# A change to a kernel

A Trainium2 kernel in raw Bass. Each change is traced through the code before it is run; then its result is given, and at the end why.

## The inputs

From the reference program:

~~~python
D_MODEL = 2048
BATCH = 1
SEQ = 256
DEPTH = 1
PLE_DIM = 256
EPS = 1e-6
SSM_EXPAND = 2
D_INNER = SSM_EXPAND * D_MODEL
SSM_HEAD_DIM = 64
SSM_HEADS = D_INNER // SSM_HEAD_DIM
SSM_GROUPS = 8
HEADS_PER_GROUP = SSM_HEADS // SSM_GROUPS
D_STATE = 128
CONV_WIDTH = 4
CHUNK = 128
CONV_DIM = D_INNER + 2 * SSM_GROUPS * D_STATE
D_POOL = D_MODEL
POOL_WINDOWS = (2, 4, 8, 16)
POOL_GROUPS = len(POOL_WINDOWS)
POOL_GROUP_DIM = D_POOL // POOL_GROUPS
D_FF = ((8 * D_MODEL // 3 + 255) // 256) * 256
IN_PROJ_DIM = D_INNER + CONV_DIM + SSM_HEADS + D_POOL + 2 * D_MODEL
kernel_name = "hybrid_ssd_pool_gated_block"
_drawn_inputs = setup_inputs
def setup_inputs(seed: int = 0) -> dict:
    key = jax.random.key(seed)
    ks = jax.random.split(key, 24)
    f32 = jnp.float32
    def nrm(k, shape, scale):
        return jax.random.normal(k, shape, f32) * scale
    def gain(k, shape):
        return 1.0 + 0.1 * jax.random.normal(k, shape, f32)
    dt0 = jnp.exp(jax.random.uniform(ks[5], (DEPTH, SSM_HEADS), f32, math.log(1e-3), math.log(1e-1)))
    dt_bias = dt0 + jnp.log(-jnp.expm1(-dt0))
    a_log = jnp.log(jax.random.uniform(ks[6], (DEPTH, SSM_HEADS), f32, 1.0, 16.0))
    return {
        "x": nrm(ks[0], (BATCH, SEQ, D_MODEL), 1.0),
        "p": nrm(ks[1], (DEPTH, BATCH, SEQ, PLE_DIM), 1.0),
        "w_in": nrm(ks[2], (DEPTH, D_MODEL, IN_PROJ_DIM), D_MODEL ** -0.5),
        "conv_w": nrm(ks[3], (DEPTH, CONV_WIDTH, CONV_DIM), CONV_WIDTH ** -0.5),
        "conv_b": nrm(ks[4], (DEPTH, CONV_DIM), 0.02),
        "dt_bias": dt_bias,
        "a_log": a_log,
        "d_skip": gain(ks[7], (DEPTH, SSM_HEADS)),
        "ssm_norm_g": gain(ks[8], (DEPTH, D_INNER)),
        "w_ssm_out": nrm(ks[9], (DEPTH, D_INNER, D_MODEL), D_INNER ** -0.5),
        "w_pool_grp": nrm(ks[10], (DEPTH, POOL_GROUPS, POOL_GROUP_DIM, POOL_GROUP_DIM), POOL_GROUP_DIM ** -0.5),
        "pool_scale": gain(ks[11], (DEPTH, D_POOL)),
        "w_pool_out": nrm(ks[12], (DEPTH, D_POOL, D_MODEL), D_POOL ** -0.5),
        "w_mix_out": nrm(ks[13], (DEPTH, D_MODEL, D_MODEL), D_MODEL ** -0.5),
        "g_pre_mix": gain(ks[14], (DEPTH, D_MODEL)),
        "g_post_mix": gain(ks[15], (DEPTH, D_MODEL)),
        "g_pre_ffn": gain(ks[16], (DEPTH, D_MODEL)),
        "g_post_ffn": gain(ks[17], (DEPTH, D_MODEL)),
        "w_ffn_in": nrm(ks[18], (DEPTH, D_MODEL, 2 * D_FF), D_MODEL ** -0.5),
        "w_ffn_out": nrm(ks[19], (DEPTH, D_FF, D_MODEL), D_FF ** -0.5),
        "w_ple_proj": nrm(ks[20], (DEPTH, PLE_DIM, D_MODEL), PLE_DIM ** -0.5),
        "w_ple_gate": nrm(ks[21], (DEPTH, D_MODEL, D_MODEL), D_MODEL ** -0.5),
    }
def setup_inputs(seed=0):
    import zlib
    import numpy as np
    out = dict(_drawn_inputs(seed))
    spreads = {}
    factors = {'conv_b': 3.431}
    for name, (base, spread) in spreads.items():
        noise = np.random.default_rng([zlib.crc32(name.encode()), seed]).standard_normal(out[name].shape)
        drawn = base * np.exp(spread * noise) if base else spread * noise
        out[name] = __import__('jax').numpy.asarray(drawn.astype(out[name].dtype))
    for name, factor in factors.items():
        out[name] = (out[name] * factor).astype(out[name].dtype)
    return out
~~~

## The kernel

This version passes the check below. Parts that the changes do not touch are left out, as marked.

~~~python
from contextlib import ExitStack
import numpy as np
import concourse.bass as bass
from concourse import mybir
from concourse.bass import ds
F32 = mybir.dt.float32
F32R = mybir.dt.float32r
ACT = mybir.ActivationFunctionType
ALU = mybir.AluOpType
AX = mybir.AxisListType
P = 128
T = 256
D = 2048
DI = 4096
GROUPS, HEADS, HD = 8, 8, 64
NH = GROUPS * HEADS
CH = 128
CONV = DI + 2 * GROUPS * CH
TAPS = 4
FF = 5632
PLE = 256
EPS = 1e-6
WINDOWS = (2, 4, 8, 16)
CW = 512
NB = CW // P
KB = D // P
NQ = D // CW
# ... lines 28 to 30 left out
RING = 4
Q_B0 = 0
Q_DT = Q_B0 + 2
Q_BC = Q_DT - 1
Q_SSD = Q_BC + 4 * 2
Q_POOL = Q_SSD + GROUPS * 4
Q_PO = Q_POOL + 2 * 5
Q_SO = Q_PO + NQ * 4
Q_MIX = Q_SO + NQ * 6
Q_FF = Q_MIX + NQ * 2
NFF = FF // CW
Q_FO = Q_FF + NFF * 4
FO_UNITS = FF // (2 * P)
Q_PP = Q_FO + NQ * FO_UNITS // 4
Q_PG = Q_PP + 1
C_BC = 0
C_SSD = C_BC + 4
C_POOL = C_SSD + 2 * GROUPS
C_PO = C_POOL + 8
C_SO = C_PO + 2 * NQ
C_MIX = C_SO + 2 * NQ
C_FF = C_MIX + NQ
C_FO = C_FF + 2 * NFF
C_PP = C_FO + NQ
C_PG = C_PP + NQ
V_PRE_MIX, V_POST_MIX, V_PRE_FFN, V_POST_FFN, V_POOL, V_SSM = 0, KB, 2 * KB, 3 * KB, 4 * KB, 5 * KB
N_VECS = 5 * KB + DI // P
NCB = CONV // P
RMS_X, RMS_MIX, RMS_X1, RMS_F = range(4)
SQ_ADDED = {RMS_X: 0, RMS_MIX: 2, RMS_F: 4}
SQ_USED = {RMS_X: 0, RMS_MIX: 2, RMS_X1: 4, RMS_F: 8, None: 10}
SQ_DONE = {RMS_X: 2, RMS_MIX: 4, RMS_X1: 8, RMS_F: 10}
PIECES = KB // 2
DT_STEPS = 12
CONV_STEPS = NB * TAPS
Y_STEPS = NB + 3
POOL_STEPS = NB + 4
def windows_of(sums, m):
    return sums[:, :, 16 - WINDOWS[m]:16 - WINDOWS[m] + T]
class Chain:
    def __init__(self, engine, sem, done=0):
        self.engine, self.sem, self.start, self.n = engine, sem, done, 0
    def step(self, instruction):
        instruction.then_inc(self.sem, 1)
        self.n += 1
        return self.n
    def wait(self, n=None):
        self.engine.wait_ge(self.sem, self.start + (self.n if n is None else n))
def build(nc, x, p, w_in, conv_w, conv_b, dt_bias, a_log, d_skip, ssm_norm_g, w_ssm_out,
          w_pool_grp, pool_scale, w_pool_out, w_mix_out, g_pre_mix, g_post_mix,
# ... lines 81 to 86 left out
    cum_dram = nc.dram_tensor("cum_scratch", (NH, T), F32, kind="Internal").ap()
    xT_dram = nc.dram_tensor("xT_scratch", (P, KB, T), F32, kind="Internal").ap()
    SBUF0 = (nc.sbuf_base + 63) // 64 * 64
    def place(name, shape, dt, kb):
        return nc.alloc_sbuf_tensor_at(name, [P] + shape, dt, offset=SBUF0 + int(kb * 1024)).ap()
# ... lines 92 to 107 left out
    decay = place("decay", [HEADS, T], F32, 112)
# ... lines 109 to 112 left out
    xdt = place("xdt", [2, HEADS, HD], F32, 136)
    xend = place("xend", [HEADS, HD], F32, 140)
    state = place("state", [HEADS * HD], F32, 142)
    yg = place("yg", [NB, T], F32, 144)
    ecum = place("ecum", [NB, CH], F32, 148)
    bn = place("bn", [CH], F32, 150)
    cbm = place("cbm", [2, CH], F32, 150.5)
    ysum = place("ysum", [T], F32, 151.5)
    yrstd = place("yrstd", [T], F32, 152.5)
    mask = place("mask", [CH], F32, 153.5)
    cwb = place("cwb", [(TAPS + 1) * NCB], F32, 154)
    tok_dt = place("tok_dt", [2, NH], F32, 155)
    tok_cum = place("tok_cum", [2, NH], F32, 155.5)
    skip = place("skip", [DI // P], F32, 156)
    to_end = place("to_end", [HEADS], F32, 156.25)
    b_own = place("b_own", [T], F32, 156.5)
    yp_hi, yp_lo = place("yp_hi", [KB, T], F32R, 96), place("yp_lo", [KB, T], F32R, 112)
    uraw = place("uraw", [NB, T], F32, 128)
    csum = place("csum", [NB, 16 + T], F32, 132)
    ypf = place("ypf", [NB, T], F32, 136.25)
    pool_hi = [place(f"pool_hi{m}", [NB, T], F32R, kb) for m, kb in enumerate((104, 108, 140.25, 144.25))]
    pool_lo = [place(f"pool_lo{m}", [NB, T], F32R, kb) for m, kb in enumerate((120, 124, 148.25, 152.25))]
    mpool = place("mpool", [KB, T], F32, 128)
    gate = place("gate", [NB, T], F32, 144)
    prod = place("prod", [NB, T], F32, 148)
# ... lines 138 to 170 left out
    with ctx:
        acc = [ctx.enter_context(nc.psum_tensor(f"acc{i}", [P, NB, T], F32)) for i in range(2)]
        bank4 = ctx.enter_context(nc.psum_tensor("bank4", [P, 512], F32))
        bank5 = ctx.enter_context(nc.psum_tensor("bank5", [P, 512], F32))
        pair = ctx.enter_context(nc.psum_tensor("pair", [P, NB, T], F32))
        def sem(name):
            return ctx.enter_context(nc.semaphore(name))
# ... lines 178 to 183 left out
        vec_landed, consts = sem("vec_landed"), sem("consts")
        vecs_t, vecs_ready = sem("vecs_t"), sem("vecs_ready")
        xt_done, xT_stored = sem("xt_done"), sem("xT_stored")
        sq_ready, sq_added, sq_used = sem("sq_ready"), sem("sq_added"), sem("sq_used")
        sq_half, std_ready, rstd_ready = sem("sq_half"), sem("std_ready"), sem("rstd_ready")
        fam = {n: (sem(n + "_f"), sem(n + "_h"), sem(n + "_l"))
               for n in ("op_h", "op_y", "op_pool", "op_yp", "op_m", "op_ff", "op_x2", "op_p")}
        dt_done, dt_steps, dt_exp, dt_log = sem("dt_done"), sem("dt_steps"), sem("dt_exp"), sem("dt_log")
        tok_done, tok_ready, cum_stored, cum_landed = (sem("tok_done"), sem("tok_ready"),
                                                       sem("cum_stored"), sem("cum_landed"))
        conv_acc, conv_tanh, conv_out = sem("conv_acc"), sem("conv_tanh"), sem("conv_out")
        cb_done, cb_taken, bn_taken, b_ready = sem("cb_done"), sem("cb_taken"), sem("bn_taken"), sem("b_ready")
        end_ready, seg_ready, decay_ready, w_ready = sem("end_ready"), sem("seg_ready"), sem("decay_ready"), sem("w_ready")
        xtr_done, xdt_ready, xend_ready = sem("xtr_done"), sem("xdt_ready"), sem("xend_ready")
        state_done, state_ready, y_done = sem("state_done"), sem("state_ready"), sem("y_done")
        y_steps, y_gated, ysq_ready, ysum_ready = sem("y_steps"), sem("y_gated"), sem("ysq_ready"), sem("ysum_ready")
        yss_done, ystd_ready, yrstd_ready = sem("yss_done"), sem("ystd_ready"), sem("yrstd_ready")
        pool_steps, merged = sem("pool_steps"), sem("merged")
        xT_landed, res_steps = sem("xT_landed"), sem("res_steps")
        x1_ready = sem("x1_ready")
        p_landed, pt_done = sem("p_landed"), sem("pt_done")
        gtanh_ready, gg_ready = sem("gtanh_ready"), sem("gg_ready")
        last_gate, rows_late = sem("last_gate"), sem("rows_late")
        o_steps, o_ready = sem("o_steps"), sem("o_ready")
        ot_done, rows_ready, out_stored = sem("ot_done"), sem("rows_ready"), sem("out_stored")
        block = ctx.enter_context(nc.Block())
        @block.sync
        def _(sp):
            def unit(q, k, src, cols=CW):
                u = 4 * q + k
                if not (isinstance(u, int) and u < RING):
                    sp.wait_ge(w_lo_done, u - RING + 1)
                dst = w_raw[:, k % RING, :, :].rearrange("p a n -> p (a n)")[:, 0:src.shape[1] * cols]
                sp.dma_start(dst.rearrange("p (k n) -> p k n", n=cols), src).then_inc(w_landed[k % RING], 16)
            def chunk(q, k0, w, col, blocks, row0=0, after=None):
                for k in range(blocks // 2):
                    r = row0 + 2 * P * k
                    unit(q, k0 + k, w[r:r + 2 * P, ds(col, CW)].rearrange("(k p) n -> p k n", p=P))
                    if after:
                        after(k)
            for j in range(NQ):
                sp.dma_start(x_in[:, :, ds(CW * j, CW)], x_rows[:, :, ds(CW * j, CW)]).then_inc(x_landed[j], 16)
            at = 0
            for v in (g_pre_mix, g_post_mix, g_pre_ffn, g_post_ffn, pool_scale, ssm_norm_g):
# ... lines 228 to 233 left out
            sp.dma_start(vrow[0:NCB, 3, :], conv_b[0].rearrange("(b c) -> b c", c=P)).then_inc(vec_landed, 16)
            sp.dma_start(head_col[0:NH, 0:1], dt_bias[0].rearrange("(h a) -> h a", a=1)).then_inc(vec_landed, 16)
            sp.dma_start(head_col[0:NH, 1:2], a_log[0].rearrange("(h a) -> h a", a=1)).then_inc(vec_landed, 16)
            sp.dma_start(dsk_row[:, :], d_skip.to_broadcast([P, NH])).then_inc(vec_landed, 16)
            chunk(Q_B0, 0, w_in, XBC0 + DI, KB)
            for k in range(4):
# ... lines 240 to 242 left out
            def group(up, first):
                g, q = up - 1, Q_SSD - 4 + 4 * up
                chunk(q, 0, w_in, XBC0 - CW + CW * up, KB)
                def decays(k):
                    if k == 6:
                        if first:
                            sp.wait_ge(cum_stored, 16)
                        else:
                            sp.wait_ge(y_done, g)
                            sp.wait_ge(y_gated, g)
                        rows = cum_dram[ds(HEADS * g, HEADS), :]
                        sp.dma_start(decay[:, :, :], rows.unsqueeze(0).to_broadcast([P, HEADS, T])).then_inc(cum_landed, 16)
                        for half in range(2):
                            odd = rows.rearrange("(b h) t -> h b t", h=2)[half:half + 1, :, CH:T]
                            sp.dma_start(ecum[HD * half:HD * half + HD, :, :],
                                         odd.to_broadcast([HD, NB, CH])).then_inc(cum_landed, 16)
                chunk(q, 8, w_in, CW * up + (Z0 - CW), KB, after=decays)
            group(1, True)
# ... lines 261 to 266 left out
            def gated(q, gate_col, w, up, blocks):
                chunk(q, 0, w_in, gate_col - CW + CW * up, KB)
                chunk(q, 8, w, CW * up - CW, blocks)
# ... lines 270 to 312 left out
        N_CONSTS = 4 + sum(WINDOWS) + 2
        @block.tensor
        def _(pe):
            def mm(o, l, r, first, last=True):
                return nc.tensor.matmul(o, lhsT=l, rhs=r, start=first, stop=last, skip_group_check=True)
            def turn(o, i, rows=P):
                return nc.tensor.transpose(o, i, ident[0:rows, 0:rows])
            def unit_products(q, k0, k, blocks, hi, lo, accum, columns):
                s = (k0 + k) % RING
                for a in range(2):
                    b = 2 * k + a
                    for n in columns:
                        o = accum[:, n, :]
                        wh = w_hi[:, s, a, P * n:P * n + P]
                        wl = w_lo[:, s, a, P * n:P * n + P]
                        mm(o, wh, hi[:, b, :], b == 0 and n % 2 == 0, False)
                        mm(o, wh, lo[:, b, :], False, False)
                        last = mm(o, wl, hi[:, b, :], False, b == blocks - 1)
                return last
# ... lines 332 to 349 left out
            def means(o, squares, first, last):
                for n in range(NB):
                    done = mm(o, mean_w[:, :], squares[:, n, :], first and n == 0, last and n == NB - 1)
                done.then_inc(sq_used, 1)
            def three_quarters(stage, squares):
                pe.wait_ge(sq_added, SQ_ADDED[stage] + 2)
                means(ss, squares, True, False)
            def last_quarter(stage, squares):
                pe.wait_ge(sq_ready, NQ * stage + NQ)
                means(ss, squares, False, True)
# ... lines 360 to 377 left out
            def by_token(k):
                if k == 1:
                    pe.wait_ge(dt_steps, DT_STEPS)
                    for i, t in enumerate((dt_T, cum_T)):
                        for a in range(2):
                            last = turn(bank5[:, P * i + NH * a:P * i + NH * a + NH],
                                        t[0:NH, P * a:P * a + P], NH)
                    last.then_inc(tok_done, 1)
# ... lines 386 to 401 left out
            def scan_turns(p_):
                pe.wait_ge(conv_out, 5 + p_)
                pe.wait_ge(cb_taken, p_ + 1)
                pe.wait_ge(bn_taken, p_ + 1)
                for i, bank in enumerate((bank4, bank5)):
                    for n in range(NB):
                        last = turn(bank[:, P * n:P * n + P], xs[:, n, CH * i:CH * i + CH])
                last.then_inc(xtr_done, 1)
            def intra(p_, i):
                for r in range(HEADS):
                    half, n = r % 2, r // 2
                    last = mm(pair[HD * half:HD * half + HD, n, CH * i:CH * i + CH],
                              xdt[:, i, r, :], decay[:, r, CH * i:CH * i + CH], True)
                return last
            def scan_first(p_):
                pe.wait_ge(xdt_ready, 2 * p_ + 2)
                pe.wait_ge(w_ready, p_ + 1)
                intra(p_, 0)
                pe.wait_ge(xend_ready, p_ + 1)
                mm(bank4[:, :], bn[:, :], xend[:, :, :].rearrange("p h d -> p (h d)"), True).then_inc(state_done, 1)
            def scan_second(p_):
                intra(p_, 1)
                pe.wait_ge(state_ready, p_ + 1)
                for n in range(NB):
                    last = mm(bank5[:, CH * n:CH * n + CH], state[:, P * n:P * n + P],
                              bc[:, ds(GROUPS + p_, 1), CH:T].rearrange("p a t -> p (a t)"), True)
                last.then_inc(y_done, 1)
            def y_squares(p_):
                pe.wait_ge(ysum_ready, p_ + 1)
                mm(pair[:, 0, :], mean_w[:, :], ysum[:, :], True).then_inc(yss_done, 1)
            def bc_products(g, first):
                pe.wait_ge(b_ready, g + 1)
                if not first:
                    pe.wait_ge(state_ready, g)
                    pe.wait_ge(y_gated, g)
                for i in range(2):
                    tokens = slice(CH * i, CH * i + CH)
                    mm(bank4[:, tokens], b_own[:, tokens],
                       bc[:, ds(GROUPS + g, 1), tokens].rearrange("p a t -> p (a t)"), True)
                turn(bank5[:, 0:CH], b_own[:, 0:CH]).then_inc(cb_done, 1)
            def group(g, c, q, own, lag):
                p_ = g - 1
                def a_side(k):
                    if lag:
                        if k == 0:
                            scan_turns(p_)
                        if k == 3:
                            scan_first(p_)
                        if k == 5:
                            scan_second(p_)
                def b_side(k):
                    if lag and k == 3:
                        y_squares(p_)
                    if own and k == 4:
                        bc_products(g, not lag)
                product(c, q, 0, KB, h_hi, h_lo, acc[0], after=a_side)
                product(c + 1, q, 8, KB, h_hi, h_lo, acc[1], after=b_side)
# ... lines 459 to 466 left out
            def yp_quarter(k):
                pe.wait_ge(fam["op_yp"][2], k // 2 + 1)
# ... lines 469 to 486 left out
            def x1_squares(k):
                if k in (2, 4, 6, 7):
                    j = (k - 1) // 2
                    pe.wait_ge(sq_ready, NQ * RMS_X1 + j + 1)
                    means(bank5[:, 0:T], sq1[:, j % 2], j == 0, j == NQ - 1)
                if k == 7:
                    pe.wait_ge(p_landed, 16)
                    for n in range(2):
                        for a in range(2):
                            last = turn(pair[:, n, P * a:P * a + P], p_in[:, a, P * n:P * n + P])
                    last.then_inc(pt_done, 1)
# ... lines 498 to 513 left out
            def rows_out(j):
                pe.wait_ge(o_ready, j + 1)
                if not (isinstance(j, int) and j == 0):
                    pe.wait_ge(rows_ready, j)
                for a in range(2):
                    for n in range(NB):
                        last = turn(pair[:, 2 * a:2 * a + 2, :].rearrange("p b t -> p (b t)")[:, P * n:P * n + P],
                                    o_T[:, n, P * a:P * a + P])
                last.then_inc(ot_done, 1)
# ... lines 523 to 534 left out
        def _(act):
            def f(o, i, fn=ACT.Copy, **kw):
                return nc.scalar.activation(o, i, fn, **kw)
            def hi_units(q, k0, n, after=None, cols=2 * CW):
                for k in range(k0, k0 + n):
                    u = 4 * q + k
                    act.wait_ge(w_landed[k % RING], 16 * (q + k // RING) + 16)
                    if not (isinstance(u, int) and u < RING):
                        act.wait_ge(unit_used, u - RING + 1)
                    src = w_raw[:, k % RING, :, :].rearrange("p a n -> p (a n)")[:, 0:cols]
                    dst = w_hi[:, k % RING, :, :].rearrange("p a n -> p (a n)")[:, 0:cols]
                    f(dst, src).then_inc(w_hi_done, 1)
                    if after:
                        after(k - k0)
            def hi_part(name, n, o, i):
                act.wait_ge(fam[name][0], n)
                f(o, i).then_inc(fam[name][1], 1)
            def summed(q, k_end):
                act.wait_ge(unit_used, 4 * q + k_end)
            def root(stage, o, mean, eps):
                act.wait_ge(sq_used, SQ_DONE[stage])
                f(o, mean, ACT.Sqrt, bias=eps).then_inc(std_ready, 1)
            for j in range(NQ):
                act.wait_ge(xt_done, j + 1)
# ... lines 559 to 562 left out
                if j == 2:
                    act.wait_ge(vecs_t, 1)
                    f(vecs[:, 0:V_SSM], bank5[:, 0:V_SSM])
                    f(vecs[:, V_SSM:N_VECS], bank5[:, V_SSM:N_VECS], scale=0.5)
                    f(cwb[:, :], bank5[:, N_VECS:N_VECS + (TAPS + 1) * NCB], scale=0.5).then_inc(vecs_ready, 1)
            act.wait_ge(sq_ready, NQ)
            act.dma_start(xT_dram, xT0[:, :, :]).then_inc(xT_stored, 16)
# ... lines 570 to 575 left out
            hi_units(Q_DT, 0, 4, cols=CW)
            f(head_col[0:NH, 2:3], head_col[0:NH, 1:2], ACT.Exp).then_inc(dt_exp, 1)
            def conv_take(n, q, k_end, accum):
                summed(q, k_end)
                if not (isinstance(n, int) and n == 0):
                    act.wait_ge(conv_out, n)
                f(xraw[:, :, :], accum[:, :, :]).then_inc(acc_taken, 1)
            def conv_tanhs(n):
                act.wait_ge(conv_acc, CONV_STEPS * (n + 1))
                f(xraw[:, :, :], xs[:, :, :], ACT.Tanh).then_inc(conv_tanh, 1)
            def softplus(c, k):
                if c == 1 and k == 4:
                    act.wait_ge(dt_steps, 2)
                    f(dt_e[0:NH, :], dt_r[0:NH, :], ACT.Exp, scale=-1.0).then_inc(dt_exp, 1)
                if c == 1 and k == 5:
                    act.wait_ge(dt_steps, 3)
                    f(dt_ln[0:NH, :], dt_u[0:NH, :], ACT.Ln).then_inc(dt_log, 1)
                if c == 2 and k == 1:
                    act.wait_ge(dt_steps, DT_STEPS)
                    act.dma_start(cum_dram, cum_T[0:NH, :]).then_inc(cum_stored, 16)
            for c in range(1, 4):
                def conv_before(k):
                    softplus(c, k)
                    if k == 3:
                        conv_take(c - 1, Q_BC + 2 * c, 0, acc[(c - 1) % 2])
                    if k == 7:
                        conv_tanhs(c - 1)
                hi_units(Q_BC + 2 * c, 0, 8, after=conv_before)
            def scan_part(k, p_, q):
                if k == 0:
                    act.wait_ge(cb_done, p_ + 1)
                    f(bn[:, :], bank5[:, 0:CH]).then_inc(bn_taken, 1)
                if k == 1:
                    act.wait_ge(cum_landed, 48 * (p_ + 1))
                    act.wait_ge(seg_ready, 2 * p_ + 1)
                    f(to_end[:, :], to_end[:, :], ACT.Exp)
                    f(decay[:, :, CH:T], decay[:, :, CH:T], ACT.Exp)
                if k == 2:
                    act.wait_ge(seg_ready, 2 * p_ + 2)
                    f(ecum[:, :, :], ecum[:, :, :], ACT.Exp)
                    f(decay[:, :, 0:CH], decay[:, :, 0:CH], ACT.Exp).then_inc(decay_ready, 1)
                if k == 3:
                    summed(q, 0)
                    f(zraw[:, :, :], acc[1][:, :, :])
                    f(ztanh[:, :, :], acc[1][:, :, :], ACT.Tanh, scale=0.5).then_inc(acc_taken, 1)
                if k == 7:
                    act.wait_ge(state_done, p_ + 1)
                    f(state[:, :], bank4[:, :]).then_inc(state_ready, 1)
                if k == 11:
                    act.wait_ge(y_gated, p_ + 1)
                    f(ztanh[:, :, :], yg[:, :, :], ACT.Square).then_inc(ysq_ready, 1)
                if k == 14:
                    act.wait_ge(yss_done, p_ + 1)
                    f(yrstd[:, :], pair[:, 0, :], ACT.Sqrt, bias=EPS).then_inc(ystd_ready, 1)
                if k == 15:
                    hi_part("op_y", p_ + 1, y_hi[:, ds(4 * p_, 4), :], yg[:, :, :])
            def group(g, lag):
                q = Q_SSD + 4 * g
                def at(k):
                    if lag:
                        scan_part(k, g - 1, q)
                    elif k == 3:
                        conv_take(3, q, 0, acc[1])
                    elif k == 7:
                        conv_tanhs(3)
                    if k == 8:
                        act.wait_ge(conv_out, 4)
                        if lag:
                            act.wait_ge(cb_done, g)
                        f(b_own[:, :], bc[:, ds(g, 1), :].rearrange("p a t -> p (a t)")).then_inc(b_ready, 1)
                    if k == 11:
                        conv_take(4 + g, q, 8, acc[0])
                    if k == 13:
                        conv_tanhs(4 + g)
                hi_units(q, 0, 16, after=at)
            act.wait_ge(xT_stored, 16)
            group(0, False)
            with act.Fori(1, GROUPS) as g:
                group(g, True)
            def pooling(k):
                if k < 16:
                    scan_part(k, GROUPS - 1, Q_POOL)
                for m in range(4):
                    if k == 8 * m + 11:
                        summed(Q_POOL, 8 * m + 8)
                        if m:
                            act.wait_ge(fam["op_pool"][0], m)
                        else:
# ... lines 664 to 680 left out
            def gate_take(m, q):
                summed(q, 8)
                if not (isinstance(m, int) and m == 0):
                    act.wait_ge(merged, m)
                f(gate[:, :, :], acc[0][:, :, :], ACT.Tanh, scale=0.5).then_inc(acc_taken, 1)
            def prod_take(m, q):
                summed(q, 0)
                f(prod[:, :, :], acc[1][:, :, :]).then_inc(acc_taken, 1)
            def po(j, q, first):
                def at(k):
                    if first:
                        pooling(40 + k)
                    if not first and k == 3:
                        prod_take(j - 1, q)
                    if k == 11:
                        gate_take(j, q)
                hi_units(q, 0, 16, after=at)
# ... lines 698 to 700 left out
            def so(j, q, first):
                def at(k):
                    if k == 3:
                        prod_take(NQ + j - 1, q)
                    if k == 6 and not first:
                        hi_part("op_m", j, m_hi[:, ds(4 * (j - 1), 4), :], prod[:, :, :])
                    if k == 11:
                        gate_take(NQ + j, q)
                hi_units(q, 0, 24, after=at)
            so(0, Q_SO, True)
            with act.Fori(1, NQ) as j:
                so(j, Q_SO + 6 * j, False)
            def post_take(stage, j, q, k_end, accum, first, squares, gain, between=None):
                summed(q, k_end)
                if j == NQ - 1:
                    act.wait_ge(sq_added, SQ_ADDED[stage] + 1)
                f(squares[:, j % 2] if j else first, accum[:, :, :], ACT.Square).then_inc(sq_ready, 1)
                if between:
                    between()
                for n in range(NB):
                    col = gain + NB * j + n
                    last = f(fg[:, NB * j + n, :], accum[:, n, :], scale=vecs[:, col:col + 1])
                last.then_inc(acc_taken, 1)
            for j in range(NQ):
                q = Q_MIX + 2 * j
                def at(k):
                    if j == 0 and k == 3:
                        prod_take(2 * NQ - 1, q)
                    if j == 0 and k == 6:
                        hi_part("op_m", NQ, m_hi[:, KB - NB:KB, :], prod[:, :, :])
                    if j > 0 and k == 3:
                        if j == 1:
                            act.wait_ge(fam["op_m"][2], NQ)
                        post_take(RMS_MIX, j - 1, q, 0, acc[(j - 1) % 2], sqs1, sq1, V_POST_MIX)
                hi_units(q, 0, 8, after=at)
            def last_quarter(half, ready, count):
                act.wait_ge(ready, count)
                act.wait_ge(sq_added, SQ_ADDED[RMS_MIX] + 1)
                blocks = slice(2 * half, 2 * half + 2)
                f(sq1[:, (NQ - 1) % 2, blocks], acc[1][:, blocks, :],
                  ACT.Square).then_inc((sq_half, sq_ready)[half], 1)
                if half:
                    root(RMS_MIX, rstd1[:, :], bank4[:, 0:T], 4 * EPS)
                for n in (2 * half, 2 * half + 1):
                    b = NB * (NQ - 1) + n
                    last = f(fg[:, b, :], acc[1][:, n, :], scale=vecs[:, V_POST_MIX + b:V_POST_MIX + b + 1])
                return last
# ... lines 748 to 751 left out
            def x1_operand(k):
                act.wait_ge(x1_ready, k + 1)
                if k >= 4:
                    act.wait_ge(fam["op_h"][2], PIECES + k - 3)
                for n in range(2):
                    b = 2 * k + n
                    last = f(hf1[:, k % 4, n, :], xT[:, b, :], scale=vecs[:, V_PRE_FFN + b:V_PRE_FFN + b + 1])
                last.then_inc(fam["op_h"][0], 1)
                hi_part("op_h", PIECES + k + 1, h_hi[:, 2 * k:2 * k + 2, :], hf1[:, k % 4])
            def x1_square(j):
                act.wait_ge(sq_used, SQ_USED[RMS_X1] + max(0, j - 1))
                f(sq1[:, j % 2], xT[:, NB * j:NB * j + NB, :], ACT.Square).then_inc(sq_ready, 1)
# ... lines 764 to 771 left out
            def ff(j, k, q, lag):
                if lag and k == 6:
                    hi_part("op_ff", j, act_hi[:, ds(4 * (j - 1), 4), :], uff[:, :, :])
                if k == 12:
                    act.wait_ge(acc_taken, C_FF + 2 * j + 1)
                    f(tg[:, :, :], graw[:, :, :], ACT.Tanh, scale=0.5).then_inc(gtanh_ready, 1)
            def first_ff(k):
                k += 11
                ff(0, k, Q_FF, False)
                if k == 14:
                    act.wait_ge(pt_done, 1)
                    f(pf[:, :, :], pair[:, 0:2, :]).then_inc(fam["op_p"][0], 1)
                    hi_part("op_p", 1, p_hi[:, :, :], pf[:, :, :])
# ... lines 785 to 790 left out
                    def at(k):
                        if j == 0 and k < 8:
                            ff(NFF, k, q, True)
                        if j > 0 and k == 3:
                            if j == 1:
                                act.wait_ge(fam["op_ff"][2], NFF)
                            post_take(RMS_F, j - 1, q, FO_UNITS * i, acc[1 - i], sqs_f, sq_f, V_POST_FFN)
                    hi_units(q, FO_UNITS * i, FO_UNITS, after=at)
            def ple_take(c):
                summed(Q_PP, c + 1)
                f(ple[:, NB * c:NB * c + NB, :], acc[c % 2][:, :, :], scale=0.5).then_inc(acc_taken, 1)
# ... lines 802 to 810 left out
            def tgate_take(j, q):
                summed(q, 0)
                if j:
                    act.wait_ge(o_ready, j)
                f(tgate[:, :, :], acc[j % 2][:, :, :], ACT.Tanh, scale=0.5).then_inc(acc_taken, 1)
            def rows_take(j):
                act.wait_ge(ot_done, j + 1)
                f(o_rows[:, :, CW * j:CW * j + CW],
                  pair[:, :, :].rearrange("p (a b) t -> p a (b t)", a=2)).then_inc(rows_ready, 1)
            for j in range(1, NQ):
                def at(k):
                    if k == 3:
                        tgate_take(j - 1, Q_PG + 2 * j)
                    if k == 7:
                        rows_take(j - 1)
                hi_units(Q_PG + 2 * j, 0, 8, after=at)
            act.wait_ge(o_ready, NQ - 1)
            for half, ready, count in ((0, half_done, 2), (1, unit_used, 4 * (Q_PG + 2 * NQ))):
                act.wait_ge(ready, count)
                blocks = slice(2 * half, 2 * half + 2)
                f(tgate[:, blocks, :], acc[1][:, blocks, :], ACT.Tanh, scale=0.5).then_inc(last_gate, 1)
            act.wait_ge(ot_done, NQ)
            f(o_rows[:, :, CW * (NQ - 1):D - CW // 2], pair[:, 0:2, :]).then_inc(rows_ready, 1)
        @block.vector
        def _(dve):
            v = nc.vector
            def lo_units(q, k0, n, after=None, cols=2 * CW):
                for k in range(k0, k0 + n):
                    dve.wait_ge(w_hi_done, 4 * q + k + 1)
                    raw, high, low = (t[:, k % RING, :, :].rearrange("p a n -> p (a n)")[:, 0:cols]
                                      for t in (w_raw, w_hi, w_lo))
                    v.tensor_tensor(low, raw, high.bitcast(F32), ALU.subtract).then_inc(w_lo_done, 1)
                    if after:
                        after(k - k0)
            def lo_part(name, n, o, i, high):
                dve.wait_ge(fam[name][1], n)
                v.tensor_tensor(o, i, high.bitcast(F32), ALU.subtract).then_inc(fam[name][2], 1)
            def inverse(stage, o):
                dve.wait_ge(std_ready, stage + 1)
                v.reciprocal(o, o).then_inc(rstd_ready, 1)
                dve.wait_ge(rstd_ready, stage + 1)
            def h_low(n0, k, hf):
                two = slice(2 * k, 2 * k + 2)
                lo_part("op_h", n0 + k + 1, h_lo[:, two, :], hf[:, k % 4], h_hi[:, two, :])
            def add_squares(stage, j, total, squares):
                dve.wait_ge(sq_ready, NQ * stage + j + 1)
                if j == 2:
                    dve.wait_ge(sq_added, SQ_ADDED[stage] + 1)
                v.tensor_tensor(total[:, :, :], total[:, :, :], squares[:, j % 2], ALU.add).then_inc(sq_added, 1)
            dve.wait_ge(consts, N_CONSTS)
            for j in (1, 2):
# ... lines 862 to 870 left out
            def x0_piece(k):
                if k >= 4:
                    dve.wait_ge(fam["op_h"][2], k - 3)
                for n in range(2):
                    b = 2 * k + n
                    last = v.scalar_tensor_tensor(hf0[:, k % 4, n, :], xT0[:, b, :],
                                                  vecs[:, V_PRE_MIX + b:V_PRE_MIX + b + 1],
                                                  rstd0[:, :], ALU.mult, ALU.mult)
                last.then_inc(fam["op_h"][0], 1)
# ... lines 880 to 888 left out
            H = slice(0, NH)
# ... lines 890 to 910 left out
                    steps.step(v.scalar_tensor_tensor(dt_T[H, :], dt_v[H, :], 0.0, dt_ln[H, :], ALU.max, ALU.add))
                    steps.wait()
                    steps.step(v.tensor_scalar(dt_a[H, :], dt_T[H, :], head_col[H, 2:3], -1.0, ALU.mult, ALU.mult))
                    steps.wait()
                    for i in range(2):
                        c = slice(CH * i, CH * i + CH)
                        steps.step(v.tensor_tensor_scan(cum_T[H, c], ones[H, 0:CH], dt_a[H, c], 0.0, ALU.mult, ALU.add))
                    assert steps.n == DT_STEPS
            def by_token(c, k):
                if c == 2 and k == 6:
                    dve.wait_ge(tok_done, 1)
                    v.tensor_copy(tok_dt[:, :, :], bank5[:, 0:2 * NH].rearrange("p (c h) -> p c h", h=NH))
                    v.tensor_copy(tok_cum[:, :, :],
                                  bank5[:, 2 * NH:4 * NH].rearrange("p (c h) -> p c h", h=NH)).then_inc(tok_ready, 1)
            def conv_blocks(n, c, block0, pair_):
                if pair_ == 0:
                    dve.wait_ge(acc_taken, c + 1)
                chain = Chain(dve, conv_acc, CONV_STEPS * n + 8 * pair_)
                col = lambda tap, b: cwb[:, ds(NCB * tap + block0 + b, 1)]
                for t in range(TAPS):
                    for b in (2 * pair_, 2 * pair_ + 1):
                        if t == 0:
                            chain.step(v.tensor_scalar(xs[:, b, :], xraw[:, b, :], col(TAPS - 1, b), col(TAPS, b),
                                                       ALU.mult, ALU.add))
                        else:
                            chain.wait(chain.n - 1)
                            chain.step(v.scalar_tensor_tensor(xs[:, b, t:T], xraw[:, b, 0:T - t], col(TAPS - 1 - t, b),
                                                              xs[:, b, t:T], ALU.mult, ALU.add))
                assert chain.n == CONV_STEPS // 2
            def conv_end(n, o):
                dve.wait_ge(conv_tanh, n + 1)
                v.scalar_tensor_tensor(o, xraw[:, :, :], 1.0, xs[:, :, :], ALU.add, ALU.mult).then_inc(conv_out, 1)
            def conv_bc(n, k):
                if k == 3 or k == 4:
                    conv_blocks(n, C_BC + n, DI // P + NB * n, k - 3)
                if k == 7:
                    conv_end(n, bc[:, ds(NB * n, NB), :])
            for c in range(1, 4):
                def at(k):
                    if c == 1:
                        softplus(k)
                    by_token(c, k)
                    conv_bc(c - 1, k)
                lo_units(Q_BC + 2 * c, 0, 8, after=at)
            def segments(p_, i):
                for r in range(HEADS):
                    seg = decay[:, r, CH * i:CH * i + CH]
                    last = v.tensor_scalar(seg, seg, tok_cum[:, i, ds(HEADS * p_ + r, 1)], 0.0,
                                           ALU.subtract, ALU.min)
                return last
            def scan_part(k, p_, z_chunk):
                heads = ds(HEADS * p_, HEADS)
                if k == 0:
                    dve.wait_ge(cb_done, p_ + 1)
                    v.tensor_tensor(cbm[:, :, :], bank4[:, 0:2 * CH].rearrange("p (c t) -> p c t", t=CH),
                                    mask[:, :].unsqueeze(1).to_broadcast([P, 2, CH]), ALU.mult).then_inc(cb_taken, 1)
                    dve.wait_ge(cum_landed, 48 * (p_ + 1))
                    v.tensor_tensor(to_end[:, :], decay[:, :, CH - 1], tok_cum[:, 0, heads],
                                    ALU.subtract).then_inc(end_ready, 1)
                    segments(p_, 1).then_inc(seg_ready, 1)
                if k == 1:
                    dve.wait_ge(end_ready, p_ + 1)
                    segments(p_, 0).then_inc(seg_ready, 1)
                if k == 3:
                    dve.wait_ge(decay_ready, p_ + 1)
                    dve.wait_ge(cb_taken, p_ + 1)
                    both = cbm[:, :, :].rearrange("p c t -> p (c t)").unsqueeze(1).to_broadcast([P, HEADS, T])
                    v.tensor_tensor(decay[:, :, :], decay[:, :, :], both, ALU.mult).then_inc(w_ready, 1)
                if k == 2:
                    dve.wait_ge(xtr_done, p_ + 1)
                    for i, bank in enumerate((bank4, bank5)):
                        v.tensor_tensor(xdt[:, i, :, :], bank[:, :].rearrange("p (h d) -> p h d", d=HD),
                                        tok_dt[:, i, heads].unsqueeze(2).to_broadcast([P, HEADS, HD]),
                                        ALU.mult).then_inc(xdt_ready, 1)
                if k == 3:
                    dve.wait_ge(xdt_ready, 2 * p_ + 1)
                    v.tensor_tensor(xend[:, :, :], xdt[:, 0, :, :], to_end[:, :].unsqueeze(2).to_broadcast([P, HEADS, HD]),
                                    ALU.mult).then_inc(xend_ready, 1)
                chain = Chain(dve, y_steps, Y_STEPS * p_)
                if k == 5:
# ... lines 991 to 1004 left out
                if k == 10:
                    dve.wait_ge(y_steps, Y_STEPS * (p_ + 1))
                    v.tensor_tensor(yg[:, :, :], yg[:, :, :], zraw[:, :, :], ALU.mult).then_inc(y_gated, 1)
                if k == 12:
                    dve.wait_ge(ysq_ready, p_ + 1)
                    v.tensor_reduce(ysum[:, :], ztanh[:, :, :].rearrange("p b t -> p t b"), axis=AX.X,
                                    op=ALU.add).then_inc(ysum_ready, 1)
                if k == 14:
                    dve.wait_ge(ystd_ready, p_ + 1)
# ... lines 1014 to 1016 left out
                        last = v.scalar_tensor_tensor(yg[:, n, :], yg[:, n, :], vecs[:, ds(V_SSM + NB * p_ + n, 1)],
                                                      yrstd[:, :], ALU.mult, ALU.mult)
                    last.then_inc(fam["op_y"][0], 1)
                if k == 15:
                    four = ds(NB * p_, NB)
                    lo_part("op_y", p_ + 1, y_lo[:, four, :], yg[:, :, :], y_hi[:, four, :])
            def group(g, lag):
                def at(k):
                    if lag:
                        scan_part(k, g - 1, C_SSD + 2 * g - 1)
                    else:
                        conv_bc(3, k)
                    if k == 11 or k == 12:
                        conv_blocks(4 + g, C_SSD + 2 * g, NB * g, k - 11)
                    if k == 14:
                        conv_end(4 + g, xs[:, :, :])
                lo_units(Q_SSD + 4 * g, 0, 16, after=at)
            dve.wait_ge(tok_ready, 1)
            group(0, False)
            with dve.Fori(1, GROUPS) as g:
                group(g, True)
            def windows(m):
                w, means = WINDOWS[m], windows_of(csum, m)
                chain = Chain(dve, pool_steps, POOL_STEPS * m)
                if m:
                    dve.wait_ge(fam["op_pool"][2], m)
                chain.step(v.memset(csum[:, :, 0:16], 0.0))
# ... lines 1044 to 1054 left out
                v.tensor_tensor(means[:, :, 0:16], means[:, :, 0:16], uraw[:, :, 0:16],
                                ALU.subtract).then_inc(fam["op_pool"][0], 1)
                assert chain.n == POOL_STEPS
            def pooling(k):
# ... lines 1059 to 1071 left out
            def merge(m, j, own):
                dve.wait_ge(acc_taken, C_PO + 2 * m + 2)
                dst = prod[:, :, :] if own else mpool[:, ds(NB * j, NB), :]
                v.scalar_tensor_tensor(dst, gate[:, :, :], 1.0, prod[:, :, :], ALU.add, ALU.mult).then_inc(merged, 1)
                if own:
                    dve.wait_ge(merged, m + 1)
                    v.tensor_tensor(dst, dst, mpool[:, ds(NB * j, NB), :], ALU.add).then_inc(fam["op_m"][0], 1)
            def m_low(j):
                four = ds(NB * j, NB)
                lo_part("op_m", j + 1, m_lo[:, four, :], prod[:, :, :], m_hi[:, four, :])
            def po(j, q, first):
                def at(k):
                    if first:
                        pooling(40 + k)
                    if not first and k == 4:
                        merge(j - 1, j - 1, False)
                lo_units(q, 0, 16, after=at)
# ... lines 1089 to 1091 left out
            def so(j, q, first):
                def at(k):
                    if k == 4:
                        if first:
                            merge(NQ - 1, NQ - 1, False)
                        else:
                            merge(NQ + j - 1, j - 1, True)
                    if k == 6 and not first:
                        m_low(j - 1)
                lo_units(q, 0, 24, after=at)
# ... lines 1102 to 1104 left out
            def last_merge(k):
                if k == 4:
                    merge(2 * NQ - 1, NQ - 1, True)
                if k == 6:
                    m_low(NQ - 1)
# ... lines 1110 to 1113 left out
            def residual(n, k, x_, rstd, ready):
                two = slice(2 * k, 2 * k + 2)
                v.tensor_tensor(fg[:, two, :], fg[:, two, :], rstd.unsqueeze(1).to_broadcast([P, 2, T]),
                                ALU.mult).then_inc(res_steps, 1)
                dve.wait_ge(res_steps, PIECES * n + k + 1)
                v.tensor_tensor(xT[:, two, :], x_[:, two, :], fg[:, two, :], ALU.add).then_inc(ready, 1)
            lo_units(Q_FF, 0, 3)
            inverse(RMS_MIX, rstd1[:, :])
# ... lines 1122 to 1131 left out
            def ff(j, k, lag):
                by_token = rstd2[:, :].unsqueeze(1).to_broadcast([P, NB, T])
                if lag and k == 3:
                    dve.wait_ge(unit_used, 4 * (Q_FF + 4 * j))
                    v.tensor_tensor(uff[:, :, :], acc[1][:, :, :], by_token, ALU.mult).then_inc(acc_taken, 1)
                if lag and k == 4:
                    dve.wait_ge(acc_taken, C_FF + 2 * j)
# ... lines 1139 to 1152 left out
            def first_ff(k):
                if k + 10 == 11:
                    inverse(RMS_X1, rstd2[:, :])
                ff(0, k + 10, False)
                if k + 10 == 15:
                    lo_part("op_p", 1, p_lo[:, :, :], pf[:, :, :], p_hi[:, :, :])
# ... lines 1159 to 1166 left out
            def x2_lo(k):
                two = slice(2 * k, 2 * k + 2)
                lo_part("op_x2", k + 1, h_lo[:, two, :], xT[:, two, :], h_hi[:, two, :])
# ... lines 1170 to 1182 left out
            def output(j):
                four = slice(NB * j, NB * j + NB)
                dve.wait_ge(acc_taken, C_PG + j + 1)
                if j:
                    dve.wait_ge(ot_done, j)
                v.scalar_tensor_tensor(o_T[:, :, :], tgate[:, :, :], 1.0, ple[:, four, :],
                                       ALU.add, ALU.mult).then_inc(o_steps, 1)
                dve.wait_ge(o_steps, j + 1)
                v.tensor_tensor(o_T[:, :, :], o_T[:, :, :], xT[:, four, :], ALU.add).then_inc(o_ready, 1)
# ... lines 1192 to 1205 left out
_INS = ["x", "p", "w_in", "conv_w", "conv_b", "dt_bias", "a_log", "d_skip", "ssm_norm_g", "w_ssm_out",
        "w_pool_grp", "pool_scale", "w_pool_out", "w_mix_out", "g_pre_mix", "g_post_mix",
        "g_pre_ffn", "g_post_ffn", "w_ffn_in", "w_ffn_out", "w_ple_proj", "w_ple_gate"]
def kernel(**inputs):
# ... lines 1210 to 1215 left out
    for name in _INS:
        a = _np.ascontiguousarray(inputs[name])
        arrays[f"in_{name}_dram"] = a
        args.append(nc.dram_tensor(f"in_{name}_dram", a.shape, _mybir.dt.from_np(a.dtype), kind="ExternalInput").ap())
    args.append(nc.dram_tensor("out_dram", (1, T, D), F32, kind="ExternalOutput").ap())
# ... lines 1221 to 1224 left out
~~~

## The check

Each version is built for the chip and then run in the instruction-level simulator with its race detector on. The run must end, and the outputs must be finite and agree with the reference within bounds. A version can fail by a data race, a semaphore race, a deadlock, NaN or inf, wrong values, a read of memory that it has not written, or a refusal by the build. The simulator fills memory that was never written with NaN and refuses most reads of bytes that still belong to an earlier tile. The race detector takes semaphore waits and drains, with what follows from them, as order. Queue order serves between TensorE's matmuls and transposes, except in the row-tile case below; on another engine it does not order a compute instruction's write after an earlier compute instruction's read, whatever the distance. It also counts as data races, when nothing orders them, two engines on one PSUM bank and 32-partition quadrant, reads included; two matmuls from different row tiles of one tiling mode into one bank and quadrant; and two Pool instructions in which different Q7 cores both read or both write the same 16 partitions, the cores being counted from each operand's start partition. A wait on an engine's compute instruction covers its earlier compute instructions. Most reads of SBUF or PSUM bytes last written under another tensor's name are refused, padding included.

## Change 1, to the kernel above

~~~diff
--- before.py
+++ after.py
@@ -193,7 +193,8 @@
                                                        sem("cum_stored"), sem("cum_landed"))
         conv_acc, conv_tanh, conv_out = sem("conv_acc"), sem("conv_tanh"), sem("conv_out")
         cb_done, cb_taken, bn_taken, b_ready = sem("cb_done"), sem("cb_taken"), sem("bn_taken"), sem("b_ready")
-        end_ready, seg_ready, decay_ready, w_ready = sem("end_ready"), sem("seg_ready"), sem("decay_ready"), sem("w_ready")
+        fall_ready = sem("fall_ready")
+        end_ready, decay_ready, w_ready = sem("end_ready"), sem("decay_ready"), sem("w_ready")
         xtr_done, xdt_ready, xend_ready = sem("xtr_done"), sem("xdt_ready"), sem("xend_ready")
         state_done, state_ready, y_done = sem("state_done"), sem("state_ready"), sem("y_done")
         y_steps, y_gated, ysq_ready, ysum_ready = sem("y_steps"), sem("y_gated"), sem("ysq_ready"), sem("ysum_ready")
@@ -601,19 +602,25 @@
                     if k == 7:
                         conv_tanhs(c - 1)
                 hi_units(Q_BC + 2 * c, 0, 8, after=conv_before)
+            def falls(p_, i):
+                for r in range(HEADS):
+                    o = decay[:, r, CH * i:CH * i + CH]
+                    last = f(o, o, ACT.Relu, scale=-1.0, bias=tok_cum[:, i, ds(HEADS * p_ + r, 1)])
+                return last
             def scan_part(k, p_, q):
                 if k == 0:
                     act.wait_ge(cb_done, p_ + 1)
                     f(bn[:, :], bank5[:, 0:CH]).then_inc(bn_taken, 1)
+                    act.wait_ge(cum_landed, 48 * (p_ + 1))
+                    falls(p_, 1)
                 if k == 1:
-                    act.wait_ge(cum_landed, 48 * (p_ + 1))
-                    act.wait_ge(seg_ready, 2 * p_ + 1)
+                    act.wait_ge(end_ready, p_ + 1)
+                    falls(p_, 0).then_inc(fall_ready, 1)
+                if k == 2:
                     f(to_end[:, :], to_end[:, :], ACT.Exp)
-                    f(decay[:, :, CH:T], decay[:, :, CH:T], ACT.Exp)
-                if k == 2:
-                    act.wait_ge(seg_ready, 2 * p_ + 2)
                     f(ecum[:, :, :], ecum[:, :, :], ACT.Exp)
-                    f(decay[:, :, 0:CH], decay[:, :, 0:CH], ACT.Exp).then_inc(decay_ready, 1)
+                    act.wait_ge(fall_ready, p_ + 1)
+                    f(decay[:, :, :], decay[:, :, :], ACT.Exp, scale=-1.0).then_inc(decay_ready, 1)
                 if k == 3:
                     summed(q, 0)
                     f(zraw[:, :, :], acc[1][:, :, :])
@@ -645,9 +652,10 @@
                         f(b_own[:, :], bc[:, ds(g, 1), :].rearrange("p a t -> p (a t)")).then_inc(b_ready, 1)
                     if k == 11:
                         conv_take(4 + g, q, 8, acc[0])
-                    if k == 13:
+                    if k == 14:
                         conv_tanhs(4 + g)
                 hi_units(q, 0, 16, after=at)
+            act.wait_ge(tok_ready, 1)
             act.wait_ge(xT_stored, 16)
             group(0, False)
             with act.Fori(1, GROUPS) as g:
@@ -952,12 +960,6 @@
                     by_token(c, k)
                     conv_bc(c - 1, k)
                 lo_units(Q_BC + 2 * c, 0, 8, after=at)
-            def segments(p_, i):
-                for r in range(HEADS):
-                    seg = decay[:, r, CH * i:CH * i + CH]
-                    last = v.tensor_scalar(seg, seg, tok_cum[:, i, ds(HEADS * p_ + r, 1)], 0.0,
-                                           ALU.subtract, ALU.min)
-                return last
             def scan_part(k, p_, z_chunk):
                 heads = ds(HEADS * p_, HEADS)
                 if k == 0:
@@ -967,10 +969,6 @@
                     dve.wait_ge(cum_landed, 48 * (p_ + 1))
                     v.tensor_tensor(to_end[:, :], decay[:, :, CH - 1], tok_cum[:, 0, heads],
                                     ALU.subtract).then_inc(end_ready, 1)
-                    segments(p_, 1).then_inc(seg_ready, 1)
-                if k == 1:
-                    dve.wait_ge(end_ready, p_ + 1)
-                    segments(p_, 0).then_inc(seg_ready, 1)
                 if k == 3:
                     dve.wait_ge(decay_ready, p_ + 1)
                     dve.wait_ge(cb_taken, p_ + 1)
@@ -1026,9 +1024,9 @@
                         scan_part(k, g - 1, C_SSD + 2 * g - 1)
                     else:
                         conv_bc(3, k)
-                    if k == 11 or k == 12:
-                        conv_blocks(4 + g, C_SSD + 2 * g, NB * g, k - 11)
-                    if k == 14:
+                    if k == 11 or k == 13:
+                        conv_blocks(4 + g, C_SSD + 2 * g, NB * g, (k - 11) // 2)
+                    if k == 15:
                         conv_end(4 + g, xs[:, :, :])
                 lo_units(Q_SSD + 4 * g, 0, 16, after=at)
             dve.wait_ge(tok_ready, 1)
~~~

### Trace

1. The diff, in order.
 - Semaphores: `seg_ready` goes, `fall_ready` comes.
 - ACT: new `falls`, eight in-place Relu activations on one token half of `decay`, with `tok_cum` as bias.
 - ACT `scan_part` k = 0, 1, 2: the `cum_landed` wait moves to k = 0. A wait on `end_ready` enters at k = 1, `falls` run at k = 0 and 1, and one Exp over all of `decay` at k = 2.
 - ACT `group`: `conv_tanhs(4 + g)` moves from k = 13 to 14; a wait `tok_ready >= 1` is put before `group(0, False)`.
 - DVE: `segments`, its two increments and the `end_ready` wait go.
 - DVE `group`: `conv_blocks` at k = 11 and 13 with pair `(k - 11) // 2`; `conv_end` at 15.

2. Arithmetic. The old DVE code formed s = min(cum[t] - tok_cum, 0), then `ACT.Exp` of s. ScalarE computes func(scale * in + bias), so `falls` gives max(tok_cum - cum[t], 0) = -s. The new Exp has `scale=-1.0` and returns exp(s). For s = 0 it gives exp(-0) = 1, as before. The column is still `HEADS * p_ + r`: p_ = 0 takes 0..7, p_ = 3 takes 24..31, p_ = 7 takes 56..63, all inside NH = 64. Half i pairs with `tok_cum[:, i, ...]` as before. Large positive differences, where the source token is later than t, are still clamped before the exponential, so no inf comes from there.

3. Operand legality. `tok_cum[:, i, ds(HEADS * p_ + r, 1)]` is [P, 1] fp32 in SBUF. The Trainium skill's ScalarE page allows scale and bias as immediates or per-partition pointers, so immediate scale with pointer bias is legal. Relu is in every table set by that page, so it can sit beside Exp. Is a register-held start a new thing on ACT? ACT already addresses `y_hi[:, ds(4 * p_, 4), :]` and `bc[:, ds(g, 1), :]` by loop value. As a bias pointer specifically it is new in the printed ACT lines; the DVE used the identical slice as a scalar pointer. No printed rule rejects it, and a small doubt about the builder stays.

4. First reads of `tok_cum` by ACT. The write is the DVE `tensor_copy` ending in `.then_inc(tok_ready, 1)`, at c = 2, k = 6. ACT gets `act.wait_ge(tok_ready, 1)` before group 0, hence before any `falls`. Can that wait hang? DVE reaches c = 2, k = 6 after hi unit 6 of Q_BC + 4; ACT has emitted all units through c = 3 before it reaches this wait. `tok_done` comes from PE after `dt_steps` 12, and the ACT Exp and Ln feeding those steps are in c = 1 or before it. Nothing printed on that path needs group 0 of ACT, so the wait is met.

5. Late readers of `tok_cum`. It occupies 155.5 to 156 KiB, and `pool_lo[3]` covers 152.25 to 156.25 KiB. Moving the reads to ACT raises the question whether the DVE write of `pool_lo[3]` follows ACT's last `falls` (p_ = 7, pooling k = 0 and 1). Pooling's DVE lines are partly left out. ACT also waits `fall_ready` 8 for that group and then raises `decay_ready` 8, on which DVE waits at k = 3. Anything the DVE writes over `tok_cum` after its k = 3 is therefore ordered after those reads, and a low part of window 3 cannot precede the pooling products at k = 8m + 11.

6. `to_end` against `falls`, first trip, p_ = 0. DVE waits `cum_landed` 48, reads `decay[:, :, CH - 1]`, writes `to_end`, increments `end_ready` to 1. ACT at k = 0 waits 48 and runs `falls(0, 1)` on columns 128..255 of each head. Does this overlap the unordered DVE read of column 127? Byte ranges interleave but do not meet. The earlier version likewise ran ACT's Exp on 128..255 beside DVE's writes to 0..127, which the detector accepted, so interleaving alone is no conflict. `falls(0, 0)` writes column 127 only after `act.wait_ge(end_ready, p_ + 1)`. That wait also orders the in-place Exp of `to_end` after its DVE write.

7. The ACT read after write on `decay`. The whole Exp at k = 2 reads what sixteen Relu instructions wrote. `fall_ready` is on the last instruction of `falls(p_, 0)`, and a wait on it covers the earlier ones, `falls(p_, 1)` included. Values are 1 at p_ = 0, 4 at p_ = 3, 8 at p_ = 7: one increment a group, a single producer. The Exps of `to_end` and `ecum` stand before that wait but read other buffers, covered by `end_ready` and by `cum_landed` 48(p_ + 1).

8. DVE consumers. At k = 3 DVE waits `decay_ready` p_ + 1 and multiplies `decay` by `cbm`; the increment is on ACT's last Exp, so `falls` and the `to_end` Exp are covered for `xend` too. The DVE read of column 127 against the DVE write at k = 3 lost a same-engine wait. It is ordered by `end_ready` to ACT, then `decay_ready` back.

9. Next round of `decay`. SP waits `y_done` g and `y_gated` g before the DMAs. For p_ = 3 that means PE has finished with the third group's weights, which followed `w_ready` and `decay_ready`. ACT's new writes wait on 48 * 4 = 192 of `cum_landed`, with all nine earlier and three current DMAs counted. For `to_end`, the DVE write waits `cb_done`; PE raises it after `state_ready` g, which lies behind `xend_ready`, so the earlier read is finished.

10. Does the earlier `cum_landed` wait stall ACT into a cycle? SP issues these DMAs after unit 14 of the preceding group, with `y_gated` from DVE k = 10 of that group. ACT is by then past all its 16 units. At k = 1 ACT waits `end_ready`, which DVE raises after lo unit 0, needing only hi unit 0 and `cb_done`. DVE's next dependence on the new work is k = 3, and ACT k = 2 comes first. PE's `scan_turns` needs `bn_taken`, incremented before the new wait. No cycle.

11. Conv timing. Pairs are (11-11)//2 = 0 and (13-11)//2 = 1, so chain starts are 16n and 16n + 8, each with 8 steps. Group 0 (n = 4): 64 to 72, then 72 to 80. ACT at k = 14 waits 16 * 5 = 80, which DVE completes after lo unit 13, needing hi 13, already issued. `conv_end` at DVE k = 15 waits `conv_tanh` 5 from ACT k = 14.

12. Crossing waits at 12 to 15. DVE k = 12 needs `ysq_ready` from ACT k = 11. PE `y_squares` follows `ysum_ready`, and ACT k = 14 waits `yss_done` and raises `ystd_ready` before `conv_tanhs`. DVE k = 14 needs that `ystd_ready`; DVE is past k = 13 by then, so ACT's `conv_acc` wait is met. At k = 15 ACT's `op_y` high part waits on DVE k = 14, and DVE's low part on ACT k = 15. No loop.

13. Neighbours of the later `conv_end`. PE's `scan_turns` in the next group waits `conv_out` 5 + p_, met at DVE k = 15. ACT's next `conv_take` at k = 11 waits `conv_out` n before overwriting `xraw`. The interposed ysum instruction touches `ztanh` and `ysum`, not `xs` or `xraw`. In group 0 `conv_bc(3, k)` still ends at k = 7, feeding the wait `conv_out` 4 at k = 8.

14. PSUM. `falls` touches none. ACT's `bank5` read and DVE's `bank4` read keep their banks, and PE writes both only after `cb_taken` and `bn_taken`.

15. Weighing. No printed line gives a race, a cycle or a changed value. The riskiest new access is ACT's in-place write of `decay` column 127 beside the DVE read for `to_end`, closed by `act.wait_ge(end_ready, p_ + 1)`. Residual doubt is the register-addressed bias and the unprinted pooling lines. The forecast is a pass.

Verdict before the run: it passes the check (chance of passing: 90 in 100).

### Result

The version passed the check.

## Why change 1 passed

A near version produced NaN or inf:

~~~text
NonfiniteError: dt.float32@decay_71_set+640:[[2048, 128], [1, 128]]_acted has 408 nonfinite elements, 2.490234375%
~~~

From that version to this one (the hunks that bear on the fault; 3 others are left out):

~~~diff
--- before.py
+++ after.py
@@ -602,8 +603,8 @@
                         conv_tanhs(c - 1)
                 hi_units(Q_BC + 2 * c, 0, 8, after=conv_before)
-            def decays(p_, i):
+            def falls(p_, i):
                 for r in range(HEADS):
                     o = decay[:, r, CH * i:CH * i + CH]
-                    last = f(o, o, ACT.Exp, bias=tok_ncum[:, i, ds(HEADS * p_ + r, 1)])
+                    last = f(o, o, ACT.Relu, scale=-1.0, bias=tok_cum[:, i, ds(HEADS * p_ + r, 1)])
                 return last
             def scan_part(k, p_, q):
@@ -611,12 +612,14 @@
                     act.wait_ge(cb_done, p_ + 1)
                     f(bn[:, :], bank5[:, 0:CH]).then_inc(bn_taken, 1)
+                    act.wait_ge(cum_landed, 48 * (p_ + 1))
+                    falls(p_, 1)
                 if k == 1:
-                    act.wait_ge(cum_landed, 48 * (p_ + 1))
+                    act.wait_ge(end_ready, p_ + 1)
+                    falls(p_, 0).then_inc(fall_ready, 1)
+                if k == 2:
+                    f(to_end[:, :], to_end[:, :], ACT.Exp)
                     f(ecum[:, :, :], ecum[:, :, :], ACT.Exp)
-                    decays(p_, 1)
-                if k == 2:
-                    act.wait_ge(end_ready, p_ + 1)
-                    f(to_end[:, :], to_end[:, :], ACT.Exp)
-                    decays(p_, 0).then_inc(decay_ready, 1)
+                    act.wait_ge(fall_ready, p_ + 1)
+                    f(decay[:, :, :], decay[:, :, :], ACT.Exp, scale=-1.0).then_inc(decay_ready, 1)
                 if k == 3:
                     summed(q, 0)
@@ -965,12 +968,11 @@
                                     mask[:, :].unsqueeze(1).to_broadcast([P, 2, CH]), ALU.mult).then_inc(cb_taken, 1)
                     dve.wait_ge(cum_landed, 48 * (p_ + 1))
-                    v.tensor_tensor(to_end[:, :], decay[:, :, CH - 1], tok_ncum[:, 0, heads],
-                                    ALU.add).then_inc(end_ready, 1)
+                    v.tensor_tensor(to_end[:, :], decay[:, :, CH - 1], tok_cum[:, 0, heads],
+                                    ALU.subtract).then_inc(end_ready, 1)
                 if k == 3:
                     dve.wait_ge(decay_ready, p_ + 1)
                     dve.wait_ge(cb_taken, p_ + 1)
                     both = cbm[:, :, :].rearrange("p c t -> p (c t)").unsqueeze(1).to_broadcast([P, HEADS, T])
-                    v.scalar_tensor_tensor(decay[:, :, :], decay[:, :, :], 1.0, both, ALU.min,
-                                           ALU.mult).then_inc(w_ready, 1)
+                    v.tensor_tensor(decay[:, :, :], decay[:, :, :], both, ALU.mult).then_inc(w_ready, 1)
                 if k == 2:
                     dve.wait_ge(xtr_done, p_ + 1)
~~~

The change takes away the DVE line with `ALU.subtract, ALU.min`, which bounded the exponent at 0 before `Exp`. A partition of `decay` is a source token, a column a later or earlier token, and `cum` falls along each chunk. Where the source is later than t, cum[t] minus `tok_cum` is therefore positive and can be large. `last = f(o, o, ACT.Relu, scale=-1.0, bias=tok_cum[:, i, ds(HEADS * p_ + r, 1)])` turns it into 0, and the later `Exp` with `scale=-1.0` gives at most 1.

The near version applied `ACT.Exp` with the negated bias directly and clamped only afterwards, by `1.0, both, ALU.min` on DVE. Its message names an activation output on `decay`, offset 640 = 2 * 256 + 128: head slot 2, second token half, so a call of `decays(p_, 1)`. Of the 128 * 128 = 16384 elements 408 were nonfinite, the stated 2.490234375%. The later minimum would turn inf into 1, but the check rejects inf on the way. That rule comes from the check and the message; the formula func(scale * in + bias) comes from the skill's ScalarE page. Which group overflowed is not printed. The ordering holds by `end_ready` before column 127 is rewritten and `fall_ready` before the joint `Exp`.

On a chip. No chip run of this version is shown, and a pass in the simulator leaves that open.

The trace in hindsight. The forecast was right. Step 2 decided it: the clamp before the exponential.

Step 10 is false twice. "needing only hi unit 0 and cb_done": DVE also waits `cum_landed` 48(p_ + 1) before `end_ready`. "ACT is by then past all its 16 units": when SP issues the row DMAs, after unit 14, unit 15's load is not yet queued; ACT has passed all 16 only on reaching its new wait. No cycle follows.

Step 14, "PE writes both only after cb_taken and bn_taken": `bc_products` writes both banks behind `state_ready` and `y_gated`; the reads stay ordered.

Steps 4 and 5 rested partly on left-out `softplus` and pooling lines. The pass settles for the checker step 3's doubt on the register-addressed bias, and the `pool_lo[3]` overlap.

To carry over. When a change moves the exponential of a difference between engines, check that the bound on the exponent is still applied before `Exp`: a minimum afterwards leaves inf in between, and this check rejects it.
